# A change to a kernel

A Trainium2 kernel in Tile. Each change is traced through the code before it is run; then its result is given, and at the end why.

## The inputs

From the reference program:

~~~python
D_MODEL = 1024
BATCH = 1
SEQ = 2048
DEPTH = 1
CTX_LEN = 256
GRID_W = 64
HG_HEADS = 8
HG_HEAD_DIM = 128
HG_WIDTH = HG_HEADS * HG_HEAD_DIM
CONV_GROUPS = 8
CONV_WIDTH = 1024
CONV_K = 3
MIX_WIDTH = HG_WIDTH + CONV_WIDTH
HG_COLS = 5 * HG_WIDTH
CONV_COLS = 4 * CONV_WIDTH
IN_COLS = HG_COLS + CONV_COLS
CHUNK = 64
EPS = 1e-6
kernel_name = 'hymba_hgrn2_shortconv_prefix_dit'
_drawn_inputs = setup_inputs
def setup_inputs(seed: int = 0) -> dict:
    key = jax.random.key(seed)
    ks = jax.random.split(key, 13)
    f32 = jnp.float32
    x = jax.random.normal(ks[0], (BATCH, SEQ, D_MODEL), f32)
    c = jax.random.normal(ks[1], (BATCH, D_MODEL), f32)
    ctx = jax.random.normal(ks[2], (BATCH, CTX_LEN, D_MODEL), f32)
    c_ctx = jax.random.normal(ks[3], (D_MODEL,), f32)
    norm_w = 1.0 + 0.02 * jax.random.normal(ks[4], (DEPTH, D_MODEL), f32)
    w_ada = 0.5 * D_MODEL ** -0.5 * jax.random.normal(ks[5], (DEPTH, D_MODEL, 3 * D_MODEL), f32)
    b_ada = 0.02 * jax.random.normal(ks[6], (DEPTH, 3 * D_MODEL), f32)
    w_in = D_MODEL ** -0.5 * jax.random.normal(ks[7], (DEPTH, D_MODEL, IN_COLS), f32)
    hg_lb_logits = 0.1 * jax.random.normal(ks[8], (2, DEPTH + 1, HG_WIDTH), f32)
    hg_onorm_w = 1.0 + 0.02 * jax.random.normal(ks[9], (DEPTH, HG_HEAD_DIM), f32)
    conv_w = CONV_K ** -0.5 * jax.random.normal(ks[10], (DEPTH, CONV_K, CONV_WIDTH), f32)
    w_out = MIX_WIDTH ** -0.5 * jax.random.normal(ks[11], (DEPTH, MIX_WIDTH, D_MODEL), f32)
    final_norm_w = 1.0 + 0.02 * jax.random.normal(ks[12], (D_MODEL,), f32)
    return {'x': x, 'c': c, 'ctx': ctx, 'c_ctx': c_ctx, 'norm_w': norm_w, 'w_ada': w_ada,
            'b_ada': b_ada, 'w_in': w_in, 'hg_lb_logits': hg_lb_logits, 'hg_onorm_w': hg_onorm_w,
            'conv_w': conv_w, 'w_out': w_out, 'final_norm_w': final_norm_w}
def setup_inputs(seed=0):
    import zlib
    import numpy as np
    out = dict(_drawn_inputs(seed))
    spreads = {}
    factors = {'ctx': 64.0,
     'c_ctx': 64.0,
     'norm_w': 6.53,
     'b_ada': 2.905,
     'hg_lb_logits': 33.684,
     'hg_onorm_w': 64.0,
     'final_norm_w': 8.357}
    for name, (base, spread) in spreads.items():
        noise = np.random.default_rng([zlib.crc32(name.encode()), seed]).standard_normal(out[name].shape)
        drawn = base * np.exp(spread * noise) if base else spread * noise
        out[name] = __import__('jax').numpy.asarray(drawn.astype(out[name].dtype))
    for name, factor in factors.items():
        out[name] = (out[name] * factor).astype(out[name].dtype)
    return out
~~~

## The kernel

This version passes the check below. Parts that the changes do not touch are left out, as marked.

~~~python
from contextlib import ExitStack
import numpy as np
import concourse.bass as bass
import concourse.tile as tile
from concourse import mybir
from concourse._compat import with_exitstack
F32 = mybir.dt.float32
F16 = mybir.dt.float16
BF16 = mybir.dt.bfloat16
I32 = mybir.dt.int32
U8 = mybir.dt.uint8
AF = mybir.ActivationFunctionType
# ... lines 13 to 18 left out
SEQ = 2048
CTX = 256
NT = SEQ + CTX
GW = 512
NG = SEQ // GW
NCH = GW // P
HK = KT // 2
HW = GW // 2
# ... lines 27 to 38 left out
PACE = {"load": 0.0, "square": 0.22, "norm": 2.51, "turn": 9.58, "late": 4.0, "c_first": 1.5,
        "c_levels": 4.27, "c_keys": 0.85, "c_states": 0.31, "values": 0.65, "begin": 1.0, "levels": 1.55, "held": 1.1,
        "level5": 2.6, "level6": 1.14, "keys": 1.0, "states": 2.0, "out": 0.53, "states2": 1.14,
        "out2": 1.0, "scale": 0.73, "turn_y": 0.54, "rstd": 0.63, "pause": 2.78}
def paced(weight, fn):
    return PACE.get(weight, weight), fn
# ... lines 45 to 47 left out
def hybrid_layer(ctx: ExitStack, tc, x, cx, w_ada, b_ada, w_in, w_out, fnorm_w, small_d, masks, ident_d, sel_d, out):
    nc = tc.nc
    V, S, G, PE, SY = nc.vector, nc.scalar, nc.gpsimd, nc.tensor, nc.sync
    cp = ctx.enter_context(tc.tile_pool(name="cp", bufs=1))
    sp = ctx.enter_context(tc.tile_pool(name="sp", bufs=8))
    wp = ctx.enter_context(tc.tile_pool(name="wp", bufs=4))
    rp = ctx.enter_context(tc.tile_pool(name="rp", bufs=10))
    scg = tc.tile_pool(name="scp", bufs=2, side="right")
    scp = scg.__enter__()
# ... lines 57 to 61 left out
    pm = ctx.enter_context(tc.tile_pool(name="pm", bufs=1, space=PSUM))
# ... lines 63 to 66 left out
    Hr = [{r: dp.tile([P, HK, 2, len(r), HW], F16, name=f"Hd{g}{r[0]}", tag=f"Hd{g}{r[0]}") for r in ROWS}
          for g in range(NG)]
    Hd = [{o: Hr[g][r][:, :, :, i] for r in ROWS for i, o in enumerate(r)} for g in range(NG)]
    Xd = dp.tile([P, KT, GW], F32, name="Xd", tag="Xd")
    Gd = [dp.tile([P, SEQ], F32, name=f"Gd{hd}", tag=f"Gd{hd}") for hd in range(HEADS)]
    yT = [dp.tile([P, 2 * HEADS, GW], F32, name=f"yT{g}", tag=f"yT{g}") for g in range(NG)]
    turn_bank = [0]
    def bank(i, nm):
        return pm.tile([P, 512], F32, tag=f"m{i}", name=nm)
# ... lines 76 to 79 left out
    def ring(nm):
        return rp.tile([P, GW], F32, tag="ring", name=nm)
    def q_tile(nm):
        return qp.tile([P, 2, GW], F32, tag="Q", name=nm, bufs=6)
    def f_tile(nm):
        return scp.tile([P, 2, GW], F32, tag="f", name=nm)
    def k_tile(nm):
        return scp.tile([P, 2, GW], F32, tag="K", name=nm)
# ... lines 88 to 91 left out
    def stage_tile(nm):
        return wp.tile([P, D], F32, tag="stage", name=nm, bufs=4)
# ... lines 94 to 97 left out
    def rsqrt(ss, n, inv_n, nm):
# ... lines 99 to 104 left out
        for _ in range(3):
# ... lines 106 to 109 left out
    def pow2_scale(rs, nm, keep=False, room=0, rb=None):
        ps = px_t(f"ss_{nm}")
        if rb is None:
# ... lines 113 to 115 left out
        if keep:
            st = cp.tile([P, 4], F32, name=f"sc_{nm}")
        else:
            st = sp.tile([P, 4], F32, tag="scale", name=f"sc_{nm}", bufs=12)
        sti = st.bitcast(I32)
# ... lines 121 to 123 left out
        return st
    def split(st, src, hi, lo):
        S.activation(hi, src, AF.Copy, scale=st[:, 0:1])
        V.scalar_tensor_tensor(lo, src, st[:, 0:1], hi, ALU.mult, ALU.subtract)
    small = cp.tile([P, sum(SMALL.values())], F32, name="small")
    SY.dma_start(small, small_d)
    par, at = {}, 0
# ... lines 131 to 147 left out
    def wa_hop(nm):
        return hp.tile([P, D], F32, tag="hop", name=nm)
    def modulate(between, vq):
        pada = pa_t("pada")
        homes = [f_tile, k_tile, f_tile, k_tile, q_tile, q_tile] + [wa_hop] * 4
# ... lines 153 to 197 left out
    def norm_group(ntile, src, row0, m, nm, first_ops=None, space=q_tile, direct=None):
# ... lines 199 to 201 left out
        before = None if first_ops is not None else "x0" if m else f"x{row0 // GW - 1}"
# ... lines 203 to 212 left out
        def scaled():
            rstd = rsqrt(ssq[:, :ntile], ntile, 1.0 / D, nm)
            for i in range(ntile):
                if i % 2 and first_ops is None:
# ... lines 217 to 225 left out
        def raw(k, space=pa_t):
            pt = transposed(k, space)
            raws[k] = ring(f"h32_{nm}{k}")
            if k % 2 and space is pa_t:
# ... lines 230 to 244 left out
        def cast(eng, hi, src):
            if eng is G:
# ... lines 247 to 257 left out
        def store2(ops, k, row, eng):
            n2 = len(ops)
# ... lines 260 to 265 left out
            pair = hp.tile([P, 2, n2, HW], F16, tag="pair", name=f"hp{ops[0]}_{nm}{k}", bufs=4)
# ... lines 267 to 269 left out
            g = row0 // GW
            if n2 == 2:
# ... lines 272 to 274 left out
        def turn(k):
# ... lines 276 to 283 left out
            if first_ops is not None:
# ... lines 285 to 294 left out
        def combine(k, a, b, whole):
            b11, b12, b21, b22 = a[:, :HW], a[:, HW:], b[:, :HW], b[:, HW:]
            t = ring(f"ht_{nm}{k}")
            t1, t2 = t[:, :HW], t[:, HW:]
            V.tensor_tensor(t1, b12, b11, ALU.subtract)
            V.tensor_tensor(t2, b22, t1, ALU.subtract)
# ... lines 301 to 307 left out
            V.tensor_tensor(b21, b21, t2, ALU.subtract)
            store2(("T4",), k, b21, G)
        return ([paced("load", lambda i=i: load(i)) for i in range(ntile)],
                [paced("square", lambda i=i: square(i)) for i in range(ntile)] + [paced("norm", norm)],
                [paced("turn", lambda k=k: turn(k)) for k in range(HK)],
                [paced("late", lambda k=k: late_turn(k)) for k in range(HK)],
# ... lines 314 to 316 left out
    def finish_w(w, nm):
        w.sx = sp.tile([P, 2], F32, tag="sx", name=f"sx_{nm}", bufs=10)
        for m in range(2):
            V.tensor_tensor(w.sx[:, m:m + 1], w.st[:, 1:2], hsc[m][:, 1:2], ALU.mult)
# ... lines 321 to 323 left out
    def load_pair(col0, col1, nm, own=False, a21_at=None):
        w = W()
        stage, rs = [], []
        for i, c0 in enumerate((col0, col1)):
            sg_ = wp.tile([P, KT, P], F32, tag="stage", name=f"ws_{nm}{i}", bufs=4)
# ... lines 329 to 340 left out
        def begin():
            w.st = pow2_scale(None, nm, rb=rs[2])
# ... lines 343 to 354 left out
            if a21_at is not None:
                w.ops["A21"] = a21_at
                split(w.st, a21, *a21_at)
        def whole():
            split(w.st, stage[0], t["a"][0], t["a"][1])
            V.tensor_tensor(a21, a11, a21, ALU.subtract)
        def part(name, src):
            return lambda: split(w.st, src(), *w.ops[name])
# ... lines 363 to 367 left out
        w.rest = [lambda: behind(lambda: sizes(0)), lambda: behind(lambda: sizes(1))] + [lambda: None] * gap
        w.rest += [begin, whole, part("S1", lambda: t["s1"]), sum_a, part("A22", lambda: a22),
# ... lines 370 to 412 left out
    def tot7_tile(nm):
        return qp.tile([P, 2 * NCH], F32, tag="tot7", name=nm, bufs=12)
    class Seg:
        def __init__(s, hd, tok0, n, m, nm):
            s.hd, s.tok0, s.n, s.m, s.nm = hd, tok0, n, m, nm
            s.small = n < GW
            s.f = s.K = None
        def open_gates(s):
            if s.f is None:
# ... lines 422 to 458 left out
        def query_end(s):
            s.Q = q_tile(f"Q_{s.nm}")
# ... lines 461 to 471 left out
        def start_levels(s):
            s.tot = ring(f"tot_{s.nm}") if s.small else scp.tile([P, 2 * GW], F32, tag="tot", name=f"tot_{s.nm}",
# ... lines 474 to 483 left out
        def mixed(s, lev):
            B = 1 << lev
            n = s.n
            s.km = scp.tile([P, GW], F32, tag="km", name=f"km{lev}_{s.nm}", bufs=3)
            S.activation(sub(s.km, 0, [[2 * B, n // (2 * B)], [B, 2], [1, B]]), mix(s.K, n, B, n // (2 * B)), AF.Copy)
        def held(s, lev):
            B = 1 << lev
            n = s.n
            qm = scp.tile([P, GW], F32, tag="qm", name=f"qm{lev}_{s.nm}", bufs=1)
# ... lines 493 to 502 left out
        def levels(s, lev):
# ... lines 504 to 506 left out
            pt = pa_t(f"A{lev}_{s.nm}")
            for i in range(2):
                for ch in range(NCH):
# ... lines 510 to 515 left out
            at = [pt[:, i * P:(i + 1) * P].rearrange("p (c t) -> p c t", c=NCH) for i in range(2)]
            if lev == 0:
                s.Ac = scp.tile([P, NCH, SB], F32, tag="Ac", name=f"Ac_{s.nm}")
                S.activation(s.Ac, at[0], AF.Copy)
            for i in range(2) if lev else (1,):
                V.copy_predicated(s.Ac, sub(mask, (lev - 1 + i) * SB, [[0, NCH], [1, SB]]), at[i])
        def level5(s):
            n = s.n
            s.pt = pa_t(f"A5_{s.nm}")
            for ch in range(NCH):
# ... lines 526 to 532 left out
        def level6(s):
            n = s.n
            for ch in range(NCH):
# ... lines 536 to 543 left out
            A3 = s.A.rearrange("p (c t) -> p c t", c=NCH)
# ... lines 545 to 569 left out
    def context_steps(h):
        s = h.ctx
        def states():
            h.S = []
            for i in range(2):
                pt = s.outer(i)
                st = new_state(f"s0_{s.nm}{i}")
                c0, c1 = order(i, 2)
                S.activation(st, pt[:, c0 * P:(c0 + 1) * P], AF.Copy)
                V.scalar_tensor_tensor(st, st, s.decay(i, c1), pt[:, c1 * P:(c1 + 1) * P], ALU.mult, ALU.add)
                h.S.append(st)
# ... lines 581 to 584 left out
        return [paced("c_first", first), paced("c_levels", lambda: s.level_ctx(range(3, NLEV))), paced("c_keys", s.key_turn),
                paced("c_states", states)]
    def scan_steps(h, s):
        prim = h.prim
        def states():
# ... lines 590 to 592 left out
            for ch in order(prim, NCH):
                s.Ss.append(Sp)
                Sn = new_state(f"S_{s.nm}_{ch}")
# ... lines 596 to 599 left out
            s.Ts = scp.tile([P, GW], F32, tag="Tsec", name=f"Ts_{s.nm}", bufs=5)
            S.activation(s.Ts, psec, AF.Copy)
        def outp():
            po = px_t(f"o_{s.nm}")
            qo = (1 - prim) * GW
            for ch, Sp in zip(order(prim, NCH), s.Ss):
# ... lines 606 to 608 left out
            s.o = s.qf[:, qo:qo + GW]
            S.activation(s.o, po, AF.Copy)
        return ([paced("values", s.value_turn), paced("begin", s.begin_levels)]
                + [paced("levels", lambda: s.levels(0)), paced("held", lambda: s.held(1)),
                   paced("levels", lambda: s.levels(2)), paced("held", lambda: s.held(3)),
                   paced("levels", lambda: s.levels(4))]
                + [paced("level5", s.level5), paced("level6", s.level6), paced("keys", s.key_turn), paced("states", states),
                   paced("out", outp)])
    ymax = cp.tile([P, 3 * HEADS, NG], F32, name="ymax")
# ... lines 618 to 620 left out
    def second_steps(h, j):
        s = h.segs[-1 - j]
        sec = 1 - h.prim
        qs = (1 - sec) * GW
        def states():
# ... lines 626 to 629 left out
            for ch in order(sec, NCH):
                s.Zs.append(Sp)
                if not (j == NG - 1 and ch == order(sec, NCH)[-1]):
                    Sn = new_state(f"Z_{s.nm}_{ch}")
# ... lines 634 to 636 left out
        def outp():
            po = px_t(f"o2_{s.nm}")
            for ch, Sp in zip(order(sec, NCH), s.Zs):
                PE.matmul(po[:, ch * P:(ch + 1) * P], s.qf[:, qs + ch * P: qs + (ch + 1) * P], Sp, start=True, stop=True)
            V.tensor_tensor(s.o, s.o, po, ALU.add)
            for ch in range(NCH):
                S.activation(junk[:, :P], s.o[:, ch * P:(ch + 1) * P], AF.Square,
                             accum_out=h.ssq[:, j * NCH + ch:j * NCH + ch + 1])
        return [paced("states2", states), paced("out2", outp)]
    def head_rstd(h):
        h.rstd = rsqrt(h.ssq, 16, 1.0 / P, f"o{h.hd}")
    def out_gates(h1, h2, g, w):
        z = [ring(f"z{h_.hd}_{g}") for h_ in (h1, h2)]
        gs = slice(g * GW, (g + 1) * GW)
        def end(i, h_):
            r = ring(f"zs{h_.hd}_{g}")
# ... lines 653 to 662 left out
    def y_steps(h, j):
        s = h.segs[-1 - j]
        def scale():
            s.sg = qp.tile([P, GW], F32, tag="sg", name=f"sg_{s.nm}", bufs=2)
            SY.dma_start(s.sg, Gd[h.hd][:, s.tok0:s.tok0 + GW])
            for ch in range(NCH):
                sl = slice(ch * P, (ch + 1) * P)
                S.activation(s.o[:, sl], s.o[:, sl], AF.Copy, scale=h.rstd[:, j * NCH + ch:j * NCH + ch + 1])
        def turn():
            pt = px_t(f"oT_{s.nm}")
            for ch in range(NCH):
# ... lines 674 to 677 left out
            put_y(h.hd, s.tok0 // GW, y)
        return [paced("scale", scale), paced("turn_y", turn)]
    class Conv:
        def __init__(s, b, groups):
            s.b, s.groups, s.nm = b, groups, f"{b}_{groups[0]}"
            s.n = HW * len(groups)
            s.cv = [None, None]
        def new(s, nm):
            return ring(f"{nm}_{s.nm}")[:, :s.n]
# ... lines 687 to 743 left out
    def seven(left, right, nk, n, nm, tick, sx, tmp, done, c11, c12, c21, c22):
# ... lines 745 to 754 left out
        def keep(ps, nm_):
            r = tmp(f"{nm_}_{nm}")
# ... lines 757 to 795 left out
    def load_C(pool, tp, names):
        for o in names:
            C[tp][o] = pool.tile([P, HK, 2, GW], F16, name=f"C{tp}{o}")
# ... lines 799 to 810 left out
    def settle(w):
        while w.rest:
            w.rest.pop(0)()
# ... lines 814 to 816 left out
    def wo_scan(k):
        for j in range(2):
            half = hp.tile([P, GW], F32, tag="pair", name=f"wos{k}{j}", bufs=4)
            SY.dma_start(half, w_out[0, k * P:(k + 1) * P, j * GW:(j + 1) * GW])
            S.activation(junk[:, :GW], half, AF.Abs, accum_out=late.rs[:, 2 * k + j:2 * k + j + 1])
# ... lines 822 to 826 left out
    Wd = {o: dp.tile([P, 2, KT, GW], F16, name=f"Wd{o}", tag=f"Wd{o}") for o in OPS}
    def wo_steps(k):
        t = {}
        def store(op, src):
            pair = rp.tile([P, 2, GW], F16, tag="ring", name=f"wp{op}_{k}")
            split(late.sc, src, pair[:, 0], pair[:, 1])
            SY.dma_start(Wd[op][:, :, k, :], pair)
        def one():
            for i in range(2):
                r = ext.op.tile([P, D], F32, tag="row", name=f"wo{i}_{k}", bufs=2)
                SY.dma_start(r, w_out[0, (k + i * KT) * P:(k + i * KT + 1) * P, :])
                t[i + 1, 1], t[i + 1, 2] = r[:, :GW], r[:, GW:]
# ... lines 839 to 849 left out
        return [paced(1.0, f_) for f_ in (one, two, lambda: store("T1", t["t1"]), three, lambda: store("T3", t[2, 2]),
# ... lines 851 to 859 left out
    Gr = dp.tile([P, GW], F32, name="Gr", tag="Gr")
    def gate_sums():
        pg, wa = [], {}
        def load(k):
            wa[k] = flat(q_tile(f"wg{k}"))
# ... lines 865 to 881 left out
        return [paced(1.0, f_) for f_ in steps_ + [rows]]
    def gate_steps():
# ... lines 884 to 899 left out
        return [paced(0.0, rows), paced(3.0, lambda: None), paced(1.0, end)]
# ... lines 901 to 907 left out
    def out_prep(t):
# ... lines 909 to 912 left out
        def load():
# ... lines 914 to 916 left out
            for i in ("11", "12", "21", "22"):
                if i == "12":
                    A[i] = wp.tile([P, KT, P], F32, tag="e", name=f"y{i}_{nm}", bufs=2)
                else:
                    A[i] = wp.tile([P, KT, P], F32, tag="stage", name=f"y{i}_{nm}", bufs=4)
# ... lines 922 to 924 left out
        def put(name, src):
            pool, x_ = (wp, "w") if nput[0] % 6 > 1 else (ext.op, "o")
            nput[0] += 1
            ops[name] = [pool.tile([P, KT, P], F16, tag=f"{x_}{y}", name=f"{y}{name}_{nm}", bufs=4 if x_ == "w" else 2)
# ... lines 929 to 956 left out
    for hd in range(HEADS):
# ... lines 958 to 961 left out
        for i, g in enumerate(order(h.prim, NG)):
            s = Seg(hd, g * GW, GW, 0, f"{hd}_{g}")
# ... lines 964 to 974 left out
    stretch = [("head", hd, i) for hd in range(HEADS) for i in range(NG)]
    stretch += [("conv", 0, g) for g in range(NG)]
# ... lines 977 to 979 left out
    for wi, (kind, a, i) in enumerate(stretch):
        units, chain, extra = [], [], []
        if kind == "head":
            h = heads[a]
            sg_, c_ = h.segs[i], h.ctx
            g = sg_.tok0 // GW
            zk, vk = z_key(h), v_key(h)
            if wi == 0:
                units += [(zk, "plain", 1, lambda ps, w, s_=sg_: s_.gate_in(0, ps, w)),
                          (zk, "plain", 2, lambda ps, w, s_=sg_: s_.gate_in(1, ps, w)),
                          (vk, "plain", 1, sg_.value_in), (vk, "plain", 2, sg_.query_in),
                          (zk, "ctx", 1, lambda ps, w, c_=c_: c_.gate_in(0, ps, w)),
                          (zk, "ctx", 2, lambda ps, w, c_=c_: c_.gate_in(1, ps, w)), (vk, "ctx", 1, c_.value_in)]
            else:
                units.append((zk, "head", g, sg_.gates))
                if i == 0:
                    units += [(zk, "ctx", 1, lambda ps, w, c_=c_: c_.gate_in(0, ps, w)),
                              (zk, "ctx", 2, lambda ps, w, c_=c_: c_.gate_in(1, ps, w))]
                units.append((vk, "head", g, sg_.values))
                if i == 0:
                    units.append((vk, "ctx", 1, c_.value_in))
            if (i % 2 == 1) if a > 1 else (a == 0 and i > 0) or (a == 1 and i == 3):
                units.append(gate_unit(h, g))
            if i == 1:
                chain += context_steps(h)
        else:
            cvx = Conv(a, [i] if kind == "conv" else [2 * i, 2 * i + 1])
            c0 = cv0 + a * P
            g = i
            units.append((wkey(c0 + 2 * 1024, c0), kind, i, cvx.first))
            units.append((wkey(c0 + 1024, c0 + 3 * 1024), kind, i, cvx.second))
        group_of.append(g if kind != "pair" else None)
        if wi > 0 and stretch[wi - 1][0] == "head":
            _, pa_h, pi = stretch[wi - 1]
            chain += scan_steps(heads[pa_h], heads[pa_h].segs[pi])
        prev = None
        if kind == "head" and a:
            prev = heads[a - 1]
        elif kind == "conv":
            prev = tail
        if prev is not None:
            if i == 1:
                for j in range(NG):
                    extra += second_steps(prev, j)
                extra.append(paced("rstd", lambda prev=prev: head_rstd(prev)))
            elif i == 2:
                extra += y_steps(prev, 0)
                if prev is tail:
                    extra += y_steps(prev, 1)
            elif i == 3:
                extra += y_steps(prev, 1) if prev is not tail else y_steps(prev, 3)
                extra += y_steps(prev, 2)
        older = None
        if i == 0 and a >= 2 and kind == "head":
            older = heads[a - 2]
        if i == 0 and kind == "conv":
            older = heads[-2]
        if older is not None:
            extra += y_steps(older, 3)
        if kind == "head" and a >= 6:
            n = (a - 6) * NG + i
            extra += [paced(0.2, lambda k=k: wo_scan(k)) for k in (2 * n, 2 * n + 1)]
        if kind == "pair":
            n = (a - 1) * 2 + i
            if n == 0:
                extra.append(paced(1.0, wo_scale))
            elif n < 9:
                rest = [paced(8.0, lambda: None)]
                extra += wo_steps(n - 1) + rest if i else rest + wo_steps(n - 1)
            elif n == 10:
                extra += gate_steps()
            elif n == 13:
                extra += [paced(w_, put_next) for w_ in (0.35, 0.35, 0.15, 0.15)]
        windows.append((units, chain, extra))
    uses = [u[0] for units, _, _ in windows for u in units]
    last = {wk: i for i, wk in enumerate(uses)}
    todo = [[], []]
    for wk in dict.fromkeys(uses):
        todo[wk[2]].append(wk)
    ws = {}
    ahead, loaded = [], []
    def load(own):
        wk = todo[own].pop(0)
        ws[wk] = load_pair(wk[0], wk[1], f"p{wk[0] // P}", own, extra_a21.pop(0) if extra_a21 and not own else None)
        loaded.append(ws[wk])
        return ws[wk]
    def load_ahead():
        if todo[0] and not ahead and not loaded[-2].rest:
            ahead.append(load(0))
    def next_w(own, wait=0):
        if todo[own] or (ahead and not own):
            flush()
            w = ahead.pop() if ahead and not own else load(own)
            if wait:
                w.rest.append(load_ahead)
                deferred.append([wait, w])
                load_ahead()
            else:
                settle(w)
    hop = {}
    queue = []
    freed = [0]
    taken = [0]
    ready = [0]
    for wi, g in enumerate(group_of):
        if g is not None and wi > 1 and g != group_of[wi - 1]:
            queue += [(wi, g, o) for o in OPS]
    def prefetch():
        while queue and taken[0] < freed[0] + HOPS and queue[0][1] <= ready[0]:
            wi_, g_, o = queue.pop(0)
            t = hop_tile(f"hop{wi_}{o}")
            SY.dma_start(t, Hd[g_][o])
            hop.setdefault(wi_, {})[o] = t
            taken[0] += 1
    own1 = {}
    x1_norm = norm_group(NCH, x, GW, 0, "x1", None, stage_tile, own1)
    plain = [hp.tile([P, 2, 2, GW], F16, tag="hop", name=f"hop0_{i}") for i in range(KT // 2)]
    a21_ = hop_tile("a21")
    extra_a21 = [[a21_[:, :, hl, i * P:(i + 1) * P] for hl in range(2)] for i in range(2)]
    taken[0] = HOPS
    first = norm_group(NCH, x, 0, 0, "x0", plain)
    for _, st in first[0]:
        st()
    cond()
    SY.dma_start(ident, ident_d)
    for _, st in first[1]:
        st()
    small_params()
    next_w(0)
    pada = modulate(lambda k: first[4][k]() if k < KT - 2 else None, lambda: next_w(0))
    ctx_norm = norm_group(2, cx, 0, 1, "c")
    for _, st in ctx_norm[0] + x1_norm[0]:
        st()
    turned = modulate_end(pada)
    for k in (KT - 2, KT - 1):
        follow(turned, first[4][k])
    affine(0, 7)
# ... lines 1117 to 1123 stand in the diff
    hop[1] = own1
    def store_own():
        for o in OPS:
            SY.dma_start(Hd[1][o], own1[o])
    def store_first():
        for o in ("B11", "B21", "B22"):
            r, half = int(o[1]) - 1, int(o[2]) - 1
            for i in range(HK // 2):
                SY.dma_start(Hd[0][o][:, 2 * i:2 * i + 2],
                             plain[r * HK // 2 + i][:, :, :, half * HW:(half + 1) * HW])
    def set_ready(g):
        ready[0] = max(ready[0], g)
        if g == 2:
            freed[0] += NCH
        prefetch()
    def merge_steps(a, b):
        out_ = []
        for o, steps in enumerate((a, b)):
            sum_ = sum(w_ for w_, _ in steps)
            at = 0.0
            for n_, (w_, fn_) in enumerate(steps):
                out_.append((at / sum_ if sum_ else 0.0, o, n_, fn_))
                at += w_
        return [(at, fn_) for at, _, _, fn_ in sorted(out_, key=lambda e: e[:3])]
    def cost(u):
        return {"head": 7 * HK, "conv": 7 * HK, "ctx": KT, "plain": 2 * KT, "pair": 14 * HK}[u[1]]
    ui = 0
    def run(wi, units, steps):
        nonlocal ui
        total = sum(cost(u) for u in units) - (0 if units[-1][1] in ("ctx", "plain") else cost(units[-1]) // 7)
        pace = [0, 0]
        def tick(weight):
            pace[0] += weight
            for d_ in deferred:
                d_[0] -= 1
            while deferred and not deferred[0][1].rest:
                deferred.pop(0)
            if deferred and deferred[0][0] <= 0:
                deferred[0][1].rest.pop(0)()
            while not pending and pace[1] < len(steps) and steps[pace[1]][0] * total <= pace[0]:
                steps[pace[1]][1]()
                pace[1] += 1
        gw = wi
        while gw and group_of[gw] is not None and group_of[gw] == group_of[gw - 1]:
            gw -= 1
        turnover = wi + 1 < len(group_of) and group_of[wi + 1] != group_of[wi]
        for un, (wk, kind, i, fn) in enumerate(units):
            w = ws[wk]
            settle(w)
            if not hasattr(w, "sx"):
                finish_w(w, f"w{ui}")
            final = turnover and kind != "ctx" and all(u[1] == "ctx" for u in units[un + 1:])
            def retire(wk=wk, at=ui):
                if last[wk] == at:
                    next_w(wk[2], 4)
            if kind == "ctx":
                finish_unit()
                ps = bank(turn_bank[0], f"u{ui}")[:, :CTX]
                turn_bank[0] = 1 - turn_bank[0]
                for k in range(KT):
                    op, kk = w.ops[(("A11", "A12"), ("S1", "A22"))[i - 1][k // HK]], k % HK
                    r = k // HK * i
                    PE.matmul(ps, op[0][:, kk], hc[:, r, 0, kk], start=k == 0, stop=False)
                    PE.matmul(ps, op[0][:, kk], hc[:, r, 1, kk], start=False, stop=False)
                    PE.matmul(ps, op[1][:, kk], hc[:, r, 0, kk], start=False, stop=k == KT - 1)
                    tick(1)
                fn(ps, w)
                retire()
            elif kind == "plain":
                ps = bank(turn_bank[0], f"u{ui}")
                turn_bank[0] = 1 - turn_bank[0]
                for half in range(2):
                    hs = slice(half * HW, (half + 1) * HW)
                    for k in range(KT):
                        op, kk = w.ops[f"A{i}{k // HK + 1}"], k % HK
                        r = [plain[k // 2][:, k % 2, hl, hs] for hl in range(2)]
                        PE.matmul(ps[:, hs], op[0][:, kk], r[0], start=k == 0, stop=False)
                        PE.matmul(ps[:, hs], op[0][:, kk], r[1], start=False, stop=False)
                        PE.matmul(ps[:, hs], op[1][:, kk], r[0], start=False, stop=k == KT - 1)
                        tick(1)
                fn(ps, w)
                retire()
            elif kind == "pair":
                def pair_step(o, last_unit=ui == len(uses) - 1):
                    tick(2)
                    if o and last_unit and o != OPS[6]:
                        load_wo(7 + OPS.index(o), 8 + OPS.index(o))
                seven(w.ops.get, lambda o, hl, k, i=i: C[i][o][:, k, hl, :], HK, GW, f"{ui}", pair_step,
                      w.sx[:, 0:1], ring, retire, *fn(w))
            else:
                def step(o, final=final):
                    tick(1)
                    if o and final and (wi > 1 or OPS.index(o) < 4):
                        freed[0] += 1
                        prefetch()
                seven(w.ops.get, lambda o, hl, k: hop[gw][o][:, k, hl, :], HK, HW, f"{ui}", step,
                      w.sx[:, 0:1], u_tile, retire, *fn(w))
            ui += 1
        while pace[1] < len(steps):
            steps[pace[1]][1]()
            pace[1] += 1
        if wi == 0:
            freed[0] += 5
        if group_of[wi] is not None:
            prefetch()
    for wi, (units, chain, extra) in enumerate(windows):
        if wi < NG - 1:
            n1 = x_norm[wi + 1]
            n2 = x_norm[wi + 2] if wi + 2 < NG else None
            ready_ = [paced(0.0, lambda g=wi + 1: set_ready(g))]
            early = (ctx_norm[1] + ctx_norm[2] + n1[1] if wi == 0 else []) + n1[2] + ready_
            if wi == 0:
                more_params()
                early.insert(0, paced(0.1, store_first))
                early += [paced(0.1, lambda: next_w(1, 6))]
            if wi == 1:
                store_own()
# ... lines 1241 to 1249 stand in the diff
        if wi == NG - 1:
            extra = extra + gate_sums()
        if wi >= NG:
            ready[0] = NG
        run(wi, units, merge_steps(chain, extra))
        if stretch[wi] == ("conv", 0, 1):
            close_scan()
        elif stretch[wi] == ("conv", 0, 3):
            afterwards.append(close_heads)
        elif stretch[wi] == ("pair", 7, 0):
            load_wo(0, 6)
            afterwards.append(lambda: load_wo(6, 7))
        elif stretch[wi] == ("pair", 7, 1):
            afterwards.append(lambda: load_wo(13, 14))
    def out_pair(t, tick):
        g = t // 2
        nm = f"o{t}"
        ops = opsd[t]
        xt, ssq = [], []
        for m in range(2):
            r0 = (2 * t + m) * P
            xt.append([ext.op.tile([P, GW], F32, tag="xt", name=f"x{m}{j}_{nm}", bufs=4) for j in range(2)])
            for j in range(2):
                SY.dma_start(xt[m][j], x[0, r0:r0 + P, j * 512:(j + 1) * 512])
            ssq.append(sp.tile([P, 16], F32, tag="ssq", name=f"fssq{m}_{nm}", bufs=4))
        def add(m, j, r):
            V.tensor_tensor(xt[m][j], xt[m][j], r, ALU.add)
            S.activation(junk[:, :512], xt[m][j], AF.Square, accum_out=ssq[m][:, j:j + 1])
        def block(m, j):
            def evac(put):
                r = ring(f"r{m}{j}_{nm}")
                put(r)
                V.tensor_tensor(r, r, late.gate[:, j * 512:(j + 1) * 512], ALU.mult)
                add(m, j, r)
                if t == NP_ - 1 and (m, j) == (1, 1):
                    G.tensor_tensor(xt[m][j], xt[m][j], late.fw[:, 512:], ALU.mult)
            return evac
        def end(m):
            V.tensor_tensor(ssq[m][:, 2:3], ssq[m][:, 0:1], ssq[m][:, 1:2], ALU.add)
            rstd = rsqrt(ssq[m][:, 2:3], 1, 1.0 / D, f"f{m}_{nm}")
            for j in range(2):
                js = slice(j * 512, (j + 1) * 512)
                if t < NP_ - 1 or (m, j) == (1, 0):
                    V.scalar_tensor_tensor(xt[m][j], xt[m][j], rstd, late.fw[:, js], ALU.mult, ALU.mult)
                else:
                    S.activation(xt[m][j], xt[m][j], AF.Copy, scale=rstd)
                    if m == 0:
                        G.tensor_tensor(xt[m][j], xt[m][j], late.fw[:, js], ALU.mult)
                r0 = (2 * t + m) * P
                (SY if j or (t == NP_ - 1 and m == 0) else S).dma_start(out[0, r0:r0 + P, js], xt[m][j])
        def c12(put):
            block(0, 1)(put)
            end(0)
        def c21(x_):
            r = ring(f"r10_{nm}")
            V.scalar_tensor_tensor(r, x_, osc[g], late.gate[:, :512], ALU.mult, ALU.mult)
            add(1, 0, r)
            end(1)
        seven(ops.get, wo_at, KT, GW, nm, tick, osc[g], ring, lambda: None, block(0, 0), c12, c21, block(1, 1))
    products = [0]
    def out_tick(o):
        if o:
            products[0] += 1
            for _ in range(2):
                if 1 < products[0] and nput[0] < products[0] + 6:
                    put_next()
    for t in range(NP_):
        out_pair(t, out_tick)
    finish_unit()
    for g_ in reversed(pools):
        g_.__exit__(None, None, None)
_INS = ['x', 'c', 'ctx', 'c_ctx', 'norm_w', 'w_ada', 'b_ada', 'w_in', 'hg_lb_logits', 'hg_onorm_w',
        'conv_w', 'w_out', 'final_norm_w']
def _arrays(inputs):
    i_ = {n: np.asarray(inputs[n]) for n in _INS}
    cols = {"cc": np.concatenate([i_["c"].reshape(KT, P), i_["c_ctx"].reshape(KT, P)]),
            "bada": i_["b_ada"][0, :2 * D].reshape(2 * KT, P), "nw": i_["norm_w"].reshape(KT, P),
            "lg": i_["hg_lb_logits"].reshape(4 * HEADS, P), "onw": i_["hg_onorm_w"].reshape(1, P),
            "cw": i_["conv_w"].reshape(3 * 8, P)}
    a = {"in_x": i_["x"], "in_ctx": i_["ctx"], "in_w_ada": i_["w_ada"], "in_b_ada": i_["b_ada"],
# ... lines 1330 to 1356 left out
~~~

## The check

Each version is built for the chip and then run in the instruction-level simulator with its race detector on. The run must end, and the outputs must be finite and agree with the reference within bounds. A version can fail by a data race, a semaphore race, a deadlock, NaN or inf, wrong values, a read of memory that it has not written, or a refusal by the build. The simulator fills memory that was never written with NaN and refuses most reads of bytes that still belong to an earlier tile. Tile gives a tile its slot at its first write; tiles of one tag take their slots in the order in which the code first writes them, while other ready work may be reordered; a deadlock over slots is found when the kernel is built.

## Change 1, to the kernel above

~~~diff
--- before.py
+++ after.py
@@ -1117,7 +1117,7 @@
     for _, st in first[2]:
         st()
     follow(lows["x0"][:3], lambda: affine(1, 7))
-    x_norm = [None, x1_norm] + [norm_group(NCH, x, g * GW, 0, f"x{g}", None, wa_hop if g == 2 else q_tile)
+    x_norm = [None, x1_norm] + [norm_group(NCH, x, g * GW, 0, f"x{g}", None, wa_hop if g == 2 else stage_tile)
                                 for g in range(2, NG)]
     for n_, o in enumerate(OPS):
         own1[o] = hop_tile(f"hop1{o}") if n_ < 4 else qp.tile([P, HK, 2, HW], F16, tag="Q", name=f"hop1{o}", bufs=6)
@@ -1241,9 +1241,10 @@
                 for _, st in n1[0]:
                     st()
                 taken[0] += NCH
-                early = n1[1] + [paced(14.0, lambda: None)] + early
-            if n2 is not None and wi:
-                early += [paced("pause", lambda: None)] + n2[0] + n2[1]
+                x3 = [st for _, st in n2[0]]
+                t2 = n1[2]
+                early = (n1[1] + [paced(14.0, lambda: None)] + t2[:2] + [paced(0.0, x3[0]), paced(0.0, x3[1])] + t2[2:3]
+                         + [paced(0.0, x3[2]), paced(0.0, x3[3])] + t2[3:] + ready_ + n2[1])
             extra = early + extra
         elif wi in (NG, NG + 1):
             extra = first[3][(wi - NG) * 2:(wi - NG) * 2 + 2] + extra
~~~

### Trace

1. The diff, hunk by hunk.
 - Hunk 1: the x3 group's four row tiles move from `q_tile` (tag "Q", 6 slots) to `stage_tile` (tag "stage" of `wp`, 4 slots). Both shapes are 1024 F32 per partition, 4 KiB.
 - Hunk 2: in window 1 the "pause" step goes. The four x3 loads move between x2's turns, and the x3 squares and norm follow `ready_`. No semaphore is written by hand, and no new PSUM tag appears.

2. Does the reordered list drop or repeat a step? HK = KT / 2 = 1024 / 128 / 2 = 4, so `n1[2]` holds four turns. `t2[:2]`, `t2[2:3]` and `t2[3:]` give 2 + 1 + 1. The old `early` in window 1 was `n1[2] + ready_`, because the wi == 0 additions do not apply. `n2[0]` has NCH = 4 loads, and `x3[0]` to `x3[3]` name them all. Here `n1` is `x_norm[2]` and `n2` is `x_norm[3]`, never None. Window 2 still runs the x3 turns through its own `n1[2]`. No step is lost.

3. Are shapes and bytes legal? `stage_tile` is `[P, D]`, exactly what x1 already passes through the same function, and the tag keeps its maximum of 4 KiB. No space grows, so this closes.

4. Who else uses "stage"? `load_pair` makes two tiles per weight pair: `sg_ = wp.tile([P, KT, P], F32, tag="stage", ..., bufs=4)`. Four x3 tiles need all four slots at once, since the norm and the turns of the group need all four rows. The slots must therefore be followed from the start.

5. Before window 0, `next_w(0)` runs directly and again through `modulate`'s callback. With no `wait` it settles, so those two weights (z and v of head 0) have an empty `rest`, and their stage tiles have had their reads issued. Then `x1_norm[0]` takes the four slots; their last listed readers are the x1 turns in window 0.

6. In window 0 the last early step is `next_w(1, 6)`. `load(1)` takes two stage tiles for the own-1 weight. Then `wait` is 6, so `load_ahead()` runs: `if todo[0] and not ahead and not loaded[-2].rest: ahead.append(load(0))`. `loaded[-2]` is the settled v weight of head 0, `ahead` is empty, and `todo[0]` still has head 1's keys. A second `load_pair` takes two more stage tiles. The tag is now full: 2 own-1 plus 2 ahead.

7. When does each pair leave? The own-1 pair is in `deferred`, is popped tick by tick, and is settled at the latest by its first unit, so its two slots come free. The ahead weight is not in `deferred`; its `rest` (sizes, `begin`, `whole`, splits) is issued only after `ahead.pop()` in a later `next_w`. The next such call is `retire`, under `last[wk] == at`.

8. When is the first retirement? Head 0's z and v keys appear in windows 0, 1, 2 and 3, so `last` falls in window 3. The gate unit for a == 0 runs at i = 1, 2, 3, and again at a == 1, i == 3. Windows 0 to 2 retire nothing that pops `ahead`. The ahead pair holds its two slots into window 3.

9. Now the x3 loads in window 1: tiles 0 and 1 can take the own-1 pair's slots. Tiles 2 and 3 need the ahead pair's slots. Those wait for the ahead weight's splits, which stand in the code after head 0's z unit of window 3.

10. Does that z unit depend on x3? Head 0's fourth segment comes from `order(h.prim, NG)`, and `group_of` makes it group 3 on the first head, matching `set_ready(wi + 1)`. Its products read `hop[gw][o]`, fetched from `Hd[3]`, which the x3 turns fill. So: x3 tiles 2 and 3 wait for a stage slot, the slot waits for the ahead splits, the splits follow the z unit, and that unit waits for x3.

11. Could the scheduler break the ring by hoisting the splits as ready work? They write operand tiles whose tags and counts stand in left-out lines 329 to 367. If those slots are the ones the retired weight gives up, the hoist is impossible. The `retire` then `next_w` pattern fits that reading, but spare operand slots cannot be excluded from the printed lines. Likewise the DMA that first writes `sg_` is unprinted; a load issued at `load_pair` is what an ahead load is for.

12. Other faults: the moved loads write fresh tiles under Tile's tracking, and the Trainium page on Tile-independent DMA order needs only the completion wait, which Tile emits. The old "Q" slots become freer, which harms nothing.

13. Forecast: the riskiest access is the first write of x3 tiles 2 and 3. The four-slot tag is shared with an ahead weight that cannot be released before x3 is consumed. A slot cycle found at build is the expected first failure; the remaining doubt is the unprinted operand slots.

Verdict before the run: it deadlocks (chance of passing: 12 in 100).

### Result

The version deadlocked.

~~~text
DeadlockException: Deadlock detected!
Tile xt_x32_1669 (needed by I-1670, InstDMACopy from kernel.py::207) is waiting for a slot of tag 'stage' of pool 'wp' (bufs=4); all of that tag's slots are held by ws_p250_1037, ws_p251_1039, xt_x30_1556, xt_x31_1558.
Tile km3_0_1_2128 (needed by I-2129, InstActivation from kernel.py::488) is waiting for a slot of tag 'km' of pool 'scp' (bufs=3); all of that tag's slots are held by km0_0_1_1951, km1_0_1_2001, km2_0_1_2039.
Tile tot_0_2_2614 (needed by I-2671, InstTensorTensor from kernel.py::409) is waiting for a slot of tag 'tot' of pool 'scp' (bufs=1); all of that tag's slots are held by tot_0_1_1949.
Tile sa_12_2348 (needed by I-2349, InstMatmult from kernel.py::751) is waiting for a slot of tag 'm0' of pool 'pm' (bufs=1); all of that tag's slots are held by sc_11_2286.
Tile sb_12_2432 (needed by I-2433, InstMatmult from kernel.py::751) is waiting for a slot of tag 'm2' of pool 'pm' (bufs=1); all of that tag's slots are held by sb_11_2184.
Tile sc_12_2495 (needed by I-2496, InstMatmult from kernel.py::751) is waiting for a slot of tag 'm1' of pool 'pm' (bufs=1); all of that tag's slots are held by sa_11_2146.
If the tiles on a line above must be live at the same time, raise bufs= for their tag or give some of them another tag.
  line 1354, in kernel: with tile.TileContext(nc) as tc:
~~~

## Trying a fix

Steps 6 to 10 found this. `ws_p250` and `ws_p251` are the ahead pair, `xt_x30` and `xt_x31` hold the other two "stage" slots, and `xt_x32` waits. A repair must hold back `load_ahead` until head 0's first retirement, when x3 is consumed.

~~~diff
--- before.py
+++ after.py
@@ -1065,5 +1065,5 @@
         return ws[wk]
     def load_ahead():
-        if todo[0] and not ahead and not loaded[-2].rest:
+        if todo[0] and not ahead and len(loaded) > 3 and not loaded[-2].rest:
             ahead.append(load(0))
     def next_w(own, wait=0):
~~~

Before window 3 `loaded` holds three weights, so both early `load_ahead` calls do nothing. The own-1 pair and four x3 tiles then pass through four slots. At the z retirement `next_w` loads the fourth weight itself, and the ahead load resumes in the old order. The weight order and slot totals stay. The remaining risk is an unprinted reader that keeps x3 tiles past their turns, or a second tag upset by the moved loads; neither seems likely. Chance of passing: 80 in 100.

The patched version passed the check.

The run confirms that holding back the ahead pair cures the slot cycle; the patched version was not run on a chip. The ahead weight is no longer loaded before window 3. "must hold back `load_ahead` until head 0's first retirement" is too strong: x3's turns end in window 2, before `ready_`. The count of three weights also rests on `modulate`'s left-out callback calls.

## Why change 1 failed

The rule comes from the check's statement on slots and the message: a tile waits at its first write until its tag has a free slot, and the release of that slot may not depend on the waiting tile. Before the change, x3's rows had the "Q" tag. The ahead pair could hold two "stage" slots into window 3 because no x3 tile waited for them.

On a chip. The build stops while the instructions are being ordered, so no program exists and nothing reaches a chip.

The trace in hindsight. Steps 6 to 9 decided the case, and the holders in the message confirm their count. The result settles step 11's open doubt: no hoisting of the splits broke the ring. Their place in the code after the z unit is not by itself a wait, and what keeps them back is not shown by the printed lines or the message. Steps 5, 8 and 10 leaned on left-out lines: how often `modulate` calls its callback, the gate unit's key, and head 0's segment order. The pass of the patched version agrees with the cycle they describe.

To carry over. When a group of tiles is moved to another tag, list every tile that holds that tag's slots across the group's whole life, prefetched weights included, and check that the lines releasing them do not themselves wait for the moved group.
